# A change to a kernel

A Trainium2 kernel in raw Bass. Each change is traced through the code before it is run; then its result is given, and at the end why.

## The inputs

From the reference program:

~~~python
D_MODEL = 1024
BATCH = 1
SEQ = 256
DEPTH = 2
HEAD_DIM = 64
ROPE_THETA = 10000.0
A_Q_HEADS = 8
A_KV_HEADS = 2
A_WINDOW = 128
A_BLOCK = 128
B_Q_HEADS = 8
B_Q_RANK = 256
B_IDX_HEADS = 8
B_IDX_DIM = HEAD_DIM
B_TOPK_MAX = 256
B_QBLOCK = 128
C_HEADS = 16
C_BLOCK = 256
C_TOPK = 3
C_QCHUNK = 16
D_FF = 4 * D_MODEL
N_EVEN = (DEPTH + 1) // 2
N_ODD = DEPTH // 2
DN_ALPHA = (2 * DEPTH) ** 0.25
DN_BETA = (8 * DEPTH) ** -0.25
LN_EPS = 1e-5
RMS_EPS = 1e-6
AB_WIDTHS = (A_Q_HEADS * HEAD_DIM, A_KV_HEADS * HEAD_DIM, A_KV_HEADS * HEAD_DIM,
             B_Q_RANK, HEAD_DIM, HEAD_DIM, B_IDX_DIM, B_IDX_HEADS)
AB_IN_WIDTH = sum(AB_WIDTHS)
AB_MIX_WIDTH = (A_Q_HEADS + B_Q_HEADS) * HEAD_DIM
C_WIDTH = C_HEADS * HEAD_DIM
GRID_W = 64
NUM_MIXERS = 2
MIX_WIDTH = D_MODEL
A_HEADS = MIX_WIDTH // HEAD_DIM
A_WIN_ROWS = 8
A_WIN_COLS = 16
B_Q_HEADS_2 = MIX_WIDTH // HEAD_DIM
B_KV_HEADS = 4
B_QBLK = 128
ROPE_SECTION = HEAD_DIM // 2
PLE_DIM = 256
NORM_EPS = 1e-6
def setup_inputs(seed=0):
    out = dict(first_inputs(seed))
    for name, value in second_inputs(seed + 1).items():
        if name != "x":
            out[name + "_2"] = value
    return out
def setup_inputs(seed=0):
    import zlib
    import numpy as np
    out = dict(_drawn_inputs(seed))
    spreads = {}
    factors = {'ab_q_norm': 8.0,
     'ab_sinks': 8.0,
     'norm_g_2': 3.835,
     'a_rpb_2': 6.535,
     'b_q_norm_2': 8.0,
     'b_k_norm_2': 8.0,
     'ple_norm_g_2': 4.694}
    for name, (base, spread) in spreads.items():
        noise = np.random.default_rng([zlib.crc32(name.encode()), seed]).standard_normal(out[name].shape)
        drawn = base * np.exp(spread * noise) if base else spread * noise
        out[name] = __import__('jax').numpy.asarray(drawn.astype(out[name].dtype))
    for name, factor in factors.items():
        out[name] = (out[name] * factor).astype(out[name].dtype)
    return out
~~~

## The kernel

This version passes the check below. Parts that the changes do not touch are left out, as marked.

~~~python
from contextlib import ExitStack
import numpy as np
import concourse.bass as bass
from concourse import mybir
F32 = mybir.dt.float32
F32R = mybir.dt.float32r
BF16 = mybir.dt.bfloat16
I32 = mybir.dt.int32
U32 = mybir.dt.uint32
ALU = mybir.AluOpType
ACT = mybir.ActivationFunctionType
AX = mybir.AxisListType.X
P = 128
S = 256
T = S // P
D = 1024
KD = D // P
HD = 64
FF = 4 * D
N_SUB = 4
ALPHA = 4 ** 0.25
LN_EPS = 1e-5
# ... lines 23 to 26 left out
GRID = 64
# ... lines 28 to 33 left out
RSQRT_MAGIC = float(0x5F3759DF)
TILE = 2048
# ... lines 36 to 38 left out
RAW_SLOTS = 5
PAIRS_HELD = 3
BANDED = 4
HIGH_SLOTS = 3
# ... lines 43 to 80 left out
def make_plan(R):
    plan, tiles = [], []
# ... lines 83 to 88 stand in the diff
    summed = {}
    def tick(name, n=1):
        count[name] += n
        return count[name]
    def rows():
        return tick("rows")
    def add(kind, **k):
        plan.append({"kind": kind, **k})
        return plan[-1]
    def banks(pairs=None):
        if pairs is None:
            b = 2 * (pair[0] % 2)
            pair[0] += 1
            pairs = (b, b + 1)
        got = [(b, uses[b]) for b in pairs]
# ... lines 104 to 129 stand in the diff
        return [(b, used + 1) for it in items for b, used in it["banks"]]
    def linears(ofs, between=None):
        known = dict(cuts)
        ends = []
        own = [banks() for _ in ofs]
        pair_after = pair[0]
        for h in range(2 if ofs[0][3] > 4 else 1):
            for bk, (w, c0, width, kc, lhs, end) in zip(own, ofs):
                step = min(4, kc)
# ... lines 139 to 145 stand in the diff
                    between = None
# ... lines 147 to 151 left out
    def split_rows(src, chunks, dst, wait, affine=None, halves=(0, 1), turned=None, after=None, pairs=None):
        for half in halves:
            a = 4 * half
            n = min(4, chunks - a)
            nb = (n + 1) // 2
            if turned:
                it = turned[half]
                plan.append(it)
                it["kind"] = "turn_split"
            else:
                it = job("turn_split", pairs if chunks <= 4 else (4 + 2 * half, 5 + 2 * half), src=src, a=a, n=n, dst=dst,
                         wait=wait, affine=affine)
            if src == "x" and updated:
                it["updated"] = updated[half]
            it["banks"] = it["banks"][:nb]
            if nb == 1:
                uses[it["banks"][0][0] + 1] -= 1
            it["after"] = after or []
            it["high"] = tick("high")
# ... lines 171 to 177 stand in the diff
        it = job("gate_row", pairs, s=s, how=how, after=value)
        summed[2] = it["job"]
        return it
    def turn(cols, slots, after, wait=0, shared=0, bank=7, engine="act"):
        return add("turn", cols=cols, slots=slots, after=after, wait=wait, shared=shared, engine=engine, banks=banks((bank,)), job=tick("job"))
    def turn_all(cols, slot, after, wait, places):
# ... lines 184 to 192 left out
        held = {}
        def scores(p, turned, pairs=(2, 3)):
# ... lines 195 to 198 left out
        def values(p, after=()):
# ... lines 200 to 205 left out
    def ada_tiles(n, bank=None):
        first = count["ada"]
        tick("ada", n)
        for i in range(first, first + n):
            (s, part), k = ADA_ORDER[i // 4], i % 4
            w = R["ada_w"][s // 2, s % 2].rearrange("(k p) n -> p k n", p=P)
            view = w[:, 2 * k:2 * k + 2, part * D:(part + 1) * D]
            if (s, part) in BY_MATMUL:
                tile(view, 2, D, "product")
                if k == 0:
                    ada_bank[s, part] = banks((bank,))[0]
                it = add("ada_product", n=tiles[-1]["n"], s=s, part=part, k=2 * k, banks=[ada_bank[s, part]])
                if k == 3:
                    end = add("ada_rows", s=s, part=part, banks=[ada_bank[s, part]], products=it["n"] + 1, after=summed.get(part))
                    ada_end[s, part] = ("rows", evicted(end))
            else:
                tile(view, 2, D, "sums")
                it = add("ada_sum", n=tiles[-1]["n"], s=s, part=part, k=2 * k, after=summed.get(part) if k == 0 and (s, part) not in LATE else None)
                if k == 3:
                    ada_end[s, part] = ("sums", 2 * (it["n"] + 1))
    def columns(s, part, pairs=None):
        how, value = ada_end[s, part]
        bk = banks(pairs)
        for b, _ in bk[1:]:
            uses[b] -= 1
        it = add("columns", s=s, part=part, how=how, after=value, banks=bk[:1], job=tick("job"))
        summed[part] = it["job"]
        if part == 1:
            add("affine", s=s)
# ... lines 235 to 291 stand in the diff
        split_rows("x", KD, "ht", 0, ("vec", gain), halves=(half,))
# ... lines 293 to 298 left out
    early = [job("turn_early", (4 + 2 * half, 5 + 2 * half), src="x", a=4 * half, n=4, dst="ht", wait=0,
                 affine=("affine", 0)) for half in range(2)]
    early = [{**it, "turned": True} for it in early]
# ... lines 302 to 332 left out
    scores, probs, values = attention([("window", h // 2, h % 2, 4 + h // 4, 640 + HD * (h // 4), h) for h in range(8)]
                                      + [("sparse", 8 + h // 2, h % 2, 6, 1088, 8 + h) for h in range(8)])
# ... lines 335 to 377 left out
    values(6), probs(7)
# ... lines 379 to 392 stand in the diff
    scores, probs, values = attention([("causal", h // 2, h % 2, 8 + h // 2, 2048 + HD * h, h) for h in range(16)])
    turned = {}
    def roped(it, c0):
        add("rope", what=[(c0, 8, None, HD)], rows=rows(), after=evicted(it))
        return count["rows"]
# ... lines 398 to 405 stand in the diff
    columns(3, 0, (7,))
# ... lines 407 to 441 left out
# ... lines 442 to 457 stand in the diff
        def split(half):
# ... lines 459 to 473 left out
        for n in range(2):
            between = (lambda: x_rows(VEC_B["norm_g"] + KD, 0)) if n and i == 0 else None
            it = linear(R["ple_w_gate_2"][i], n * 512, 512, KD, "ht", ("ple", n, 2 * i + 1), between=between)
# ... lines 477 to 493 stand in the diff
    bias_rows = count["rows"]
# ... lines 495 to 536 left out
    pair[0] = 0
    kv, q0 = linears([(w, c0, 512, KD, "ht", ("tok", c0, (2, 0), 512)) for c0 in (1024, 0)], second_half)
# ... lines 539 to 544 left out
    scores, probs, values = attention([("full", h // 2, h % 2, 8 + h // 4, 1280 + HD * (h // 4), h) for h in range(16)])
# ... lines 546 to 549 left out
        first = p < 4
        turned[p] = turned[p + 1] = turn([P * p, P * (p + 1)], (p, p + 1), evicted(q0 if first else q1), q0_rows if first else q1_rows,
                                         shared=1 if first else 2)
# ... lines 553 to 578 left out
    add("final", ssq=count["ssq"], rows=tick("rows", 2))
# ... lines 580 to 595 stand in the diff
    for t in order:
        slot = min(range(RAW_SLOTS), key=lambda i: (held[i]["turn"] if held[i] else -1, i))
        filled[slot] += 1
        t["slot"], t["full"], t["old"] = slot, 16 * filled[slot], held[slot]
        held[slot] = t
    return plan, order, split, [t for t in tiles if t["kind"] == "sums"], [t for t in tiles if t["kind"] == "product"]
def block_kernel(nc, R, out, toeplitz):
    plan, order, split, sum_tiles, product_tiles = make_plan(R)
    p_after = [2 * (max(i["g"] for i in plan if i["kind"] == "probs" and i["mode"] == mode) + 1) for mode in ("near", "full")]
    with ExitStack() as ctx:
# ... lines 606 to 611 left out
        ht_hi = sb("ht_hi", [P, KD, S], F32R)
        ht_lo = sb("ht_lo", [P, KD, S], F32R)
# ... lines 614 to 619 left out
        w_hi = sb("w_hi", [P, HIGH_SLOTS, TILE], F32R)
        full = sb("full", [P, 4, 512])
        probs = sb("probs", [P, 2, 2, T, S])
        probs_t = sb("probs_t", [P, 2, 4, P])
        biased = sb("biased", [P, 2, T, S])
# ... lines 625 to 630 left out
        aff = sb("aff", [P, N_SUB + 1, 2, KD])
# ... lines 632 to 636 left out
        stats = sb("stats", [P, T, 2, 6])
        meanvar = sb("meanvar", [P, T, 2])
        ssq = sb("ssq", [P, T, 2])
        rms = sb("rms", [P, 4, 2, T])
        small = sb("small", [P, 3, 16])
        bits = sb("bits", [P, 16], U32)
        rstd = sb("rstd", [P, 16])
# ... lines 644 to 651 left out
# ... lines 652 to 657 stand in the diff
        g_row = over(near_bias, 0, "g_row", [P, D])
# ... lines 659 to 666 left out
        vec_rows = over(qkt, 4 * D, "vec_rows", [P, 2, P])
# ... lines 668 to 674 stand in the diff
        pool_b = over(biased, 2 * D, "pool_b", [P, 512])
        assert nc.lookup_mloc(near_bias).dims[1] >= 24 * D
        bank = [ctx.enter_context(nc.psum_tensor(f"bank{b}", [P, 512], F32)) for b in range(8)]
# ... lines 678 to 691 left out
        low_done = sem("low_done")
        tile_done = sem("tile_done")
        half_done = sem("half_done")
        sums_done = sem("sums_done")
        product_done = sem("product_done")
        job_done = sem("job_done")
        bank_free = [sem(f"bank_free{b}") for b in range(8)]
        high_copied = sem("high_copied")
        split_done = sem("split_done")
        scaled = sem("scaled")
        pool_rows = sem("pool_rows")
        rows_ready = sem("rows_ready")
        silu_ready = sem("silu_ready")
        affine_ready = sem("affine_ready")
# ... lines 706 to 717 left out
        probs_turned = sem("probs_turned")
# ... lines 719 to 729 left out
        ident = const("ident")
        sources = {"x": x, "xhat": u, "o": u}
        def raw_tile(t):
            return raw[:, t["slot"], 0:t["kc"] * t["cols"]]
# ... lines 734 to 740 stand in the diff
# ... lines 741 to 747 left out
        def came(engine, it, t):
            if t == 0:
                engine.wait_ge(half_done, it["half"])
            else:
                engine.wait_ge(tile_done, it["tile"] + 1)
# ... lines 753 to 776 left out
        def _(sp):
# ... lines 778 to 789 left out
            for r, t in enumerate(order):
# ... lines 791 to 800 left out
                dst = raw_tile(t).rearrange("p (k n) -> p k n", k=t["kc"])
                sp.dma_start(dst, t["view"]).then_inc(raw_in[t["slot"]], 16)
            for t in range(T):
                sp.wait_ge(rows_ready, plan[-1]["rows"] - T + t + 1)
                sp.dma_start(out[0, t * P:(t + 1) * P, :], u[:, t, :]).then_inc(out_done, 16)
# ... lines 806 to 812 stand in the diff
# ... lines 813 to 832 left out
            for s in range(N_SUB):
# ... lines 834 to 837 left out
                pool.dma_start(gate_row[:, :], R["ada_b"][s // 2, s % 2, 2 * D:3 * D].partition_broadcast(P)).then_inc(gate_in, 16)
                if s == 3:
# ... lines 840 to 848 stand in the diff
                    nc.gpsimd.tensor_tensor(x[:, t, :], x[:, t, :], b_row[:, :], ALU.add).then_inc(resid_done, 1)
            for i in range(2):
                pool.wait_ge(probs_turned, p_after[i])
# ... lines 852 to 865 left out
        def _(act):
            steps = [0]
            def link(ins):
                steps[0] += 1
                ins.then_inc(act_step, 1)
                act.wait_ge(act_step, steps[0])
            highs = [0]
            def split_high(until):
                for n in range(highs[0], min(until + 1, len(split))):
                    high_part(n)
                highs[0] = max(highs[0], until + 1)
# ... lines 877 to 884 stand in the diff
                                     accum_out=ssq[:, t, n:n + 1]).then_inc(ssq_ready, 1)
# ... lines 886 to 889 left out
            nc.scalar.activation(cs[:, 1, :], vec[:, VEC_A["c"]:VEC_A["c"] + KD], ACT.Tanh, scale=0.5).then_inc(tanh_ready, 1)
# ... lines 891 to 893 left out
            for it in plan:
# ... lines 895 to 906 left out
                elif kind == "turn_split":
# ... lines 908 to 915 left out
                    for c in range(m):
# ... lines 917 to 920 left out
                        elif it["affine"][0] == "affine":
                            ins = nc.scalar.activation(dst, ps, ACT.Identity, scale=aff[:, it["affine"][1], 0, k:k + 1],
                                                       bias=aff[:, it["affine"][1], 1, k:k + 1])
# ... lines 924 to 927 left out
# ... lines 928 to 933 stand in the diff
                    if it["after"]:
                        act.wait_ge(job_done, it["after"])
                    nc.scalar.activation(ada_sum[:, it["part"], 0:512], bank[b][:, :], ACT.Copy).then_inc(bank_free[b], 1)
                elif kind == "turn" and it["engine"] == "act":
                    b, _ = it["banks"][0]
                    a, z = it["slots"]
# ... lines 940 to 954 stand in the diff
                        nc.scalar.activation(full[:, b, :], full[:, b, :], ACT.Square).then_inc(bank_free[b], 1)
                        act.wait_ge(bank_free[b], used + 1)
                        nc.scalar.activation(hid_hi[:, it["buf"], it["c0"]:it["c0"] + 2, :],
                                             full[:, b, :].rearrange("p (c s) -> p c s", c=2), ACT.Copy).then_inc(high_copied, 1)
                    elif end[0] in ("tok", "silu"):
# ... lines 960 to 966 stand in the diff
                            if end[0] == "silu":
# ... lines 968 to 1027 left out
        def _(pe):
            def enter(banks):
                for b, used in banks:
                    if used:
                        pe.wait_ge(bank_free[b], used)
            for it in plan:
# ... lines 1034 to 1113 left out
                elif kind == "turn":
# ... lines 1115 to 1118 left out
                    if it["wait"]:
                        pe.wait_ge(rows_ready, it["wait"])
                    b, _ = it["banks"][0]
                    for c, col in enumerate(it["cols"]):
                        for t in range(T):
                            o = c * S + t * P
                            mm = nc.tensor.transpose(bank[b][:, o:o + P], tok[:, t, col:col + P], ident)
                    mm.then_inc(job_done, 1)
# ... lines 1127 to 1133 stand in the diff
                    if it["lhs"] == "ht":
                        a_hi, a_lo = ht_hi[:, :, :], ht_lo[:, :, :]
                    elif it["lhs"] == "plt":
# ... lines 1137 to 1143 stand in the diff
                            c = it["off"] + k
                            nc.tensor.matmul(dst, a_hi[:, c, rows], lo[:, k, :], start=it["first"] and k == 0, stop=False)
                            nc.tensor.matmul(dst, a_hi[:, c, rows], hi[:, k, :], start=False, stop=False)
# ... lines 1147 to 1152 stand in the diff
                    enter([(b, used)])
                    pe.wait_ge(split_done, it["cut"][0])
                    pe.wait_ge(low_done, n + 1)
                    hi, lo = views(n)
# ... lines 1157 to 1222 left out
        def _(dve):
            steps = [0]
            def link(ins):
                steps[0] += 1
                ins.then_inc(dve_step, 1)
                dve.wait_ge(dve_step, steps[0])
# ... lines 1229 to 1241 left out
            def split_low(until):
                for n in range(lows[0], min(until + 1, len(split))):
                    weight_low(n)
                lows[0] = max(lows[0], until + 1)
# ... lines 1246 to 1250 left out
            def low_part(lo, v, hi):
                nc.vector.tensor_tensor(lo, v, hi.bitcast(F32), ALU.subtract).then_inc(split_done, 1)
                cuts[0] += 1
            def rsqrt(v, n):
                y, a, b = rstd[:, 0:n], small[:, 1, 0:n], small[:, 2, 0:n]
                link(nc.vector.tensor_scalar(bits[:, 0:n], v.bitcast(U32), 1, None, ALU.logical_shift_right))
                link(nc.vector.tensor_scalar(y.bitcast(U32), bits[:, 0:n], -1.0, RSQRT_MAGIC, ALU.mult, ALU.add))
                for _ in range(3):
# ... lines 1259 to 1264 stand in the diff
                        w = nh * HD
# ... lines 1266 to 1315 left out
            for it in plan:
# ... lines 1317 to 1372 left out
                elif kind == "turn_split":
# ... lines 1374 to 1385 left out
                                ins = nc.vector.tensor_scalar(dst, ps, aff[:, it["affine"][1], 0, k:k + 1], aff[:, it["affine"][1], 1, k:k + 1],
                                                              ALU.mult, ALU.add)
# ... lines 1388 to 1398 left out
                    dve.wait_ge(high_copied, it["high"])
                    low_part(lo_all[:, c0:c0 + m, :], full[:, b % 4, 0:m * S].rearrange("p (c s) -> p c s", c=m), hi_all[:, c0:c0 + m, :])
                elif kind == "turn" and it["engine"] == "dve":
                    b, _ = it["banks"][0]
# ... lines 1403 to 1417 stand in the diff
                        dve.wait_ge(bank_free[b], used + 1)
                        hi = hid_hi[:, it["buf"], it["c0"] + 2:it["c0"] + 4, :]
# ... lines 1420 to 1422 left out
                        dve.wait_ge(high_copied, it["high"])
# ... lines 1424 to 1426 left out
                    elif end[0] == "y_ln":
# ... lines 1428 to 1434 stand in the diff
                            link(nc.vector.scalar_tensor_tensor(u[:, t, cols], x[:, t, cols], ALPHA, tmp_a[:, :], ALU.mult, ALU.add))
# ... lines 1436 to 1441 left out
                    elif end[0] == "y_rms":
                        cols = slice(end[1] * 512, (end[1] + 1) * 512)
                        for t, (b, used) in enumerate(it["banks"]):
                            came(dve, it, t)
                            nc.vector.tensor_tensor(x[:, t, cols], bank[b][:, :], x[:, t, cols], ALU.add).then_inc(bank_free[b], 1)
                            dve.wait_ge(bank_free[b], used + 1)
                    elif end[0] == "ple":
                        cols = slice(end[1] * 512, (end[1] + 1) * 512)
                        for t, (b, used) in enumerate(it["banks"]):
                            dve.wait_ge(bank_free[b], used + 1)
                            link(nc.vector.scalar_tensor_tensor(tmp_a[:, :], full[:, 2 * end[1] + t, :], 1.0, tok[:, t, cols], ALU.add, ALU.mult))
# ... lines 1453 to 1466 stand in the diff
                    nc.vector.tensor_tensor(x[:, 0, :], x[:, 0, :], b_row[:, :], ALU.add).then_inc(first_rows, 1)
                    dve.wait_ge(first_rows, 1)
                elif kind in ("rms", "final"):
                    dve.wait_ge(ssq_ready, it["ssq"])
# ... lines 1471 to 1631 left out
    arrays, rows = {}, {}
# ... lines 1633 to 1635 left out
        rows[name] = nc.dram_tensor(f"in_{name}", a.shape, mybir.dt.from_np(a.dtype), kind="ExternalInput").ap()
# ... lines 1637 to 1643 left out
~~~

## The check

Each version is built for the chip and then run in the instruction-level simulator with its race detector on. The run must end, and the outputs must be finite and agree with the reference within bounds. A version can fail by a data race, a semaphore race, a deadlock, NaN or inf, wrong values, a read of memory that it has not written, or a refusal by the build. The simulator fills memory that was never written with NaN and refuses most reads of bytes that still belong to an earlier tile.

## Change 1, to the kernel above

~~~diff
--- before.py
+++ after.py
@@ -83,6 +83,7 @@
     count = {"split": 0, "ada": 0, "sums": 0, "product": 0, "job": 0, "rows": 0, "cut": 0, "pair": 0, "index": 0, "gated": 0, "ssq": 0, "high": 0, "x": 0, "half": 0}
     cuts = {}
     uses = [0] * 8
+    rows_of = {}
     cut_of = {}
     pair = [0]
     updated = {}
@@ -104,26 +105,37 @@
         for b in pairs:
             uses[b] += 1
         return got
-    def tile(view, kc, cols, kind):
-        tiles.append({"view": view, "kc": kc, "cols": cols, "kind": kind, "n": tick(kind) - 1})
+    def tile(view, kc, cols, kind, spare=False, look=2):
+        tiles.append({"view": view, "kc": kc, "cols": cols, "kind": kind, "n": tick(kind) - 1, "spare": spare, "look": look,
+                      "turned": 2 * sum(i["kind"] == "probs" for i in plan)})
         return tiles[-1]["n"]
+    def again(n):
+        t = next(t for t in tiles if t["kind"] == "split" and t["n"] == n)
+        tiles.remove(t)
+        tiles.append(t)
     def job(kind, pairs=None, **k):
         return add(kind, banks=banks(pairs), job=tick("job"), **k)
     def linear(w, c0, width, kc, lhs, end, between=None):
         return linears([(w, c0, width, kc, lhs, end)], between)[0]
     def opened(w, c0, width, kc, lhs, end, pairs=None):
-        held = []
+        held, own = [], {}
         step = min(4, kc)
         v = w.rearrange("(k p) n -> p k n", p=P)
-        def emit(h, ahead=None):
-            if h == 0:
+        def emit(h, ahead=None, ts=(0, 1), cut=None, spare=False, look=2, ends=True):
+            if not held:
                 held.extend(banks(pairs))
-            n = tile(v[:, h * step:(h + 1) * step, c0:c0 + width], step, width, "split")
+            if h not in own:
+                own[h] = tile(v[:, h * step:(h + 1) * step, c0:c0 + width], step, width, "split", spare, look)
+            elif ts == (1,):
+                again(own[h])
             last = h == kc // step - 1
-            it = add("tokens", tile=n, kc=step, width=width, lhs=lhs, off=h * step, banks=held, first=h == 0, last=last,
-                     cut=cuts[lhs][h], enter=h == 0, half=tick("half"), ahead_by=ahead)
-            if last:
+            it = add("tokens", tile=own[h], kc=step, width=width, lhs=lhs, off=h * step, banks=held, first=h == 0, last=last,
+                     cut=cut or cuts[lhs][h], enter=h == 0, ahead_by=ahead, ts=ts)
+            if 0 in ts:
+                it["half"] = tick("half")
+            if last and ends:
                 it["end"] = end
+                it["ends"] = ts if ends is True else ends
             return it
         return emit
     def evicted(*items):
@@ -139,7 +151,7 @@
                 v = w.rearrange("(k p) n -> p k n", p=P)
                 n = tile(v[:, h * step:(h + 1) * step, c0:c0 + width], step, width, "split")
                 last = h == kc // step - 1
-                it = add("tokens", tile=n, kc=step, width=width, lhs=lhs, off=h * step, banks=bk,
+                it = add("tokens", tile=n, kc=step, width=width, lhs=lhs, off=h * step, banks=bk, ts=(0, 1), ends=(0, 1),
                          first=h == 0, last=last, cut=(cuts if len(ofs) > 1 else known)[lhs][h], enter=h == 0, half=tick("half"))
                 if between:
                     between()
@@ -171,7 +183,7 @@
             place = it["banks"][0][0] % 4
             it["emptied"] = cut_of.get(place, 0)
             tick("cut", nb)
-            cut_of[place] = count["cut"]
+            cut_of[place] = cut_of[(place + 1) % 4] = count["cut"]
             cuts[dst] = (count["cut"] if a == 0 else cuts[dst][0], count["cut"])
     def gate_row(s, pairs=None):
         how, value = ada_end[s, 2]
@@ -235,57 +247,132 @@
     def mlp(layer, end):
         w1 = R["mlp_w1"][layer].rearrange("(k p) n -> p k n", p=P)
         w2 = R["mlp_w2"][layer].rearrange("(k p) n -> p k n", p=P)
-        yb = {n: banks((4 + 2 * n, 5 + 2 * n)) for n in range(2)}
+        yb = {}
         hid_cut = {}
-        enter = {0: True, 1: True}
-        need = cuts["ht"]
-        def up(g, ada=()):
+        parted = {}
+        def ended(it, bk):
+            it["end"] = "hidden"
+            it["high"] = tick("high")
+            it["emptied"] = max(cut_of.get(b, 0) for b, _ in bk)
+            tick("cut", 2)
+            for b, _ in bk:
+                cut_of[b] = count["cut"]
+        def entered(s):
+            bk = banks((0, 1))
+            two = [tile(w1[:, :, h * 256:(h + 1) * 256], KD, 256, "split", h == 1) for h in range(2)]
+            def part(t):
+                for h in range(2):
+                    if t:
+                        again(two[h])
+                    it = add("up_tokens", tile=two[h], h=h, t=t, banks=bk, cut=cuts["ht", t], ahead_by=1 if h == t else 0 if t == 0 else 1)
+                    if t == 0:
+                        it["half"] = tick("half")
+                it["end"] = "biased"
+            across(s, 0, (4, 5), ("act", "act"))
+            norm_ln(s - 1, 1)
+            if layer < 2:
+                ada_tiles(1, 7)
+            part(0)
+            across(s, 1, (4, 5), ("act", "dve"))
+            if layer < 2:
+                ada_tiles(1, 7)
+            part(1)
+            pair[0] = 1
+            return [(b, used + 1) for b, used in bk]
+        def up(g, ada=(), copied=None):
             for j in range(2):
+                if copied and j == 0:
+                    continue
                 bk = banks()
                 for h in range(2):
                     c0 = g * 1024 + j * 512 + h * 256
                     n = tile(w1[:, :, c0:c0 + 256], KD, 256, "split")
-                    it = add("hidden", tile=n, half=h, banks=bk, cut=need, buf=g % 2, c0=4 * j)
+                    it = add("hidden", tile=n, half=h, banks=bk, cut=cuts["ht"], buf=g % 2, c0=4 * j)
                     if 2 * j + h in ada:
                         ada_tiles(1)
-                it["end"] = "hidden"
-                it["high"] = tick("high")
-                it["emptied"] = cut_of.get(bk[0][0], 0)
-                tick("cut", 2)
-                cut_of[bk[0][0]] = count["cut"]
+                    if copied and h == 0:
+                        over = add("turn_hidden", after=copied, banks=banks((0, 1)), buf=0, c0=0, job=tick("job"))
+                        ended(over, over["banks"])
+                ended(it, bk)
             hid_cut[g] = count["cut"]
         def down(g, ada=()):
             for n in range(2):
+                if g == 0:
+                    yb[n] = banks((4 + 2 * n, 5 + 2 * n))
                 for h in range(2):
                     k0 = g * 8 + h * 4
-                    t = tile(w2[:, k0:k0 + 4, n * 512:(n + 1) * 512], 4, 512, "split")
-                    it = add("tokens", tile=t, kc=4, width=512, lhs=("hid", g % 2), off=h * 4, banks=yb[n],
+                    t = tile(w2[:, k0:k0 + 4, n * 512:(n + 1) * 512], 4, 512, "split", look=4 if (g, n, h) == (3, 0, 1) else 2)
+                    if g == 3 and n == 1:
+                        parted[h] = (t, k0)
+                        continue
+                    it = add("tokens", tile=t, kc=4, width=512, lhs=("hid", g % 2), off=h * 4, banks=yb[n], ts=(0, 1),
                              first=g == 0 and h == 0, last=g == 3 and h == 1, cut=hid_cut[g], enter=g == 0 and h == 0, half=tick("half"))
                     if 2 * n + h in ada:
                         ada_tiles(1)
-                if g == 3:
-                    it["end"] = ("y_ln", n, 2 * layer + 1)
+                if g == 3 and n == 0:
+                    it["end"], it["ends"] = ("y_ln", n, 2 * layer + 1), (0, 1)
+            if g < 3:
+                return
+            for t in range(T):
+                for h in range(2):
+                    if t:
+                        again(parted[h][0])
+                    it = add("tokens", tile=parted[h][0], kc=4, width=512, lhs=("hid", 1), off=h * 4, banks=yb[1], ts=(t,),
+                             first=False, last=h == 1, cut=hid_cut[3], enter=False, ahead_by=3 if (t, h) == (0, 0) else 2 if h == 0 else 1)
+                    if t == 0:
+                        it["half"] = tick("half")
+                it["end"], it["ends"] = ("y_ln", 1, 2 * layer + 1), (t,)
+                if t == 0:
+                    norm_ln(2 * layer + 1, 0)
         each = (0, 1, 2, 3)
         if layer == 0:
-            up(0)
+            up(0, copied=entered(1))
             gate_row(1)
-            up(1), down(0, each), up(2), down(1, each), up(3)
+            up(1, (3,)), down(0, each), up(2, (3,)), down(1, each), up(3, (1, 3))
             columns(2, 0)
             columns(2, 1)
-            down(2, each), down(3, each)
-            ada_tiles(4, 3)
+            down(2, each), down(3)
         else:
-            up(0)
+            up(0, copied=entered(3))
             gate_row(3)
             add("bias_table", rows=rows(), part=1)
             up(1), down(0), up(2), down(1), up(3), down(2), down(3)
-    def norm_ln(s):
-        it = add("ln", s=s)
-        it["rows"] = tick("rows", 2)
-        return it["rows"]
-    def turned_rows(wait, s):
-        split_rows("xhat", KD, "ht", wait, ("affine", s))
-        next(i for i in plan if i["kind"] == "ln" and i["s"] == s - 1)["cut"] = count["cut"]
+    def norm_ln(s, t):
+        rows_of[s, t] = add("ln", s=s, t=t, rows=rows())
+    def across(s, t, places, engines):
+        for half in range(2):
+            it = add("turn_rows", s=s, t=t, a=4 * half, banks=banks((places[half],)), job=tick("job"), wait=rows_of[s - 1, t]["rows"],
+                     engine=engines[half])
+            place = places[half] % 4
+            it["emptied"] = cut_of.get(place, 0)
+            if it["engine"] == "act":
+                it["high"] = tick("high")
+            cut_of[place] = tick("cut")
+        cuts["ht", t] = (count["cut"] - 1, count["cut"])
+        cuts["ht"] = cuts["ht", t]
+        if t == 1:
+            for i in range(T):
+                rows_of[s - 1, i]["cut"] = count["cut"]
+    def last_tiles(s):
+        y[0](1, 3, look=3)
+        y[1](1, 2, ts=(0,))
+        norm_ln(s, 0)
+        y[1](1, 2, ts=(1,))
+        ada_tiles(2, 7)
+    def halves(first, s, extra, ends=True):
+        across(s, 0, (0, 1), ("act", "act"))
+        if extra:
+            ada_tiles(2, 3)
+        norm_ln(s - 1, 1)
+        first(0, 1, ts=(0,), cut=cuts["ht", 0][0])
+        early = first(1, 0, ts=(0,), cut=cuts["ht", 0][1], spare=True, ends=ends)
+        across(s, 1, (4, 5), ("act", "dve"))
+        if extra:
+            ada_tiles(2, 3)
+        first(0, 1, ts=(1,))
+        late = first(1, 1, ts=(1,), ends=(1,) if ends else (0, 1))
+        late["half"] = early["half"]
+        return late
     def norm_rms(i):
         add("rms", ssq=count["ssq"], i=i)
     def x_rows(gain, half):
@@ -379,14 +466,8 @@
     y[1](0)
     o_last = values(7)
     split_rows("o", KD, "ht", 0, halves=(1,), after=evicted(o_last))
-    y[0](1)
-    y[1](1)
-    ada_tiles(4, 7)
-    r = norm_ln(0)
-    turned_rows(r, 1)
+    last_tiles(0)
     mlp(0, None)
-    r = norm_ln(1)
-    turned_rows(r, 2)
     w = R["c_w_in"][0]
     q, k, v = ([opened(w, c0 + j * 512, 512, KD, "ht", ("tok", c0 + j * 512, scale, 512), None if j == 0 and c0 < 2 * D else (0, 1))
                 for j in range(2)] for c0, scale in ((0, -SCALE), (D, 1.0), (2 * D, 1.0)))
@@ -398,8 +479,7 @@
     def turn_pair(p, items, wait):
         turned[p] = turn([P * p, D + P * p], (p, 8 + p), evicted(*items), wait)
     pair[0] = 0
-    q[0](0)
-    q0 = q[0](1)
+    q0 = halves(q[0], 2, True)
     roped(q0, 0)
     k[0](0)
     k0 = k[0](1)
@@ -442,16 +522,8 @@
     y[1](0)
     o_last = values(7)
     split_rows("o", KD, "ht", 0, halves=(1,), after=evicted(o_last))
-    y[0](1)
-    y[1](1)
-    ada_tiles(4, 7)
-    r = norm_ln(2)
-    turned_rows(r, 3)
+    last_tiles(2)
     mlp(1, None)
-    last_rows = norm_ln(3)
-    def stream_rows():
-        add("resid", s=3)
-        tick("ssq", 4)
     def out_rows(i, steps, col):
         w = R[("a" if i == 0 else "b") + "_w_out_2"][0]
         y = [opened(w, n * 512, 512, KD, "ht", ("y_rms", n), (2 * n, 2 * n + 1)) for n in range(2)]
@@ -477,17 +549,16 @@
             it["x"] = tick("x", 2)
             updated[n] = ("x", it["x"])
             tick("ssq", 2)
-    split_rows("xhat", KD, "ht", last_rows, ("affine", 4))
     w = R["a_w_in_2"][0]
     q, k, v = ([opened(w, c0 + j * 512, 512, KD, "ht", ("tok", c0 + j * 512, (0, 0), 512), None if j == 0 and c0 < 2 * D else (0, 1))
                 for j in range(2)] for c0 in (0, D, 2 * D))
     g = [opened(w, 3 * D + j * 512, 512, KD, "ht", ("silu", 3 * D + j * 512, (0, 1), 512, j), (0, 1)) for j in range(2)]
     scores, probs, values = attention([("near", h // 2, h % 2, 8 + h // 2, 2048 + HD * h, h) for h in range(16)])
     pair[0] = 0
-    q[0](0)
-    stream_rows()
-    q0 = q[0](1)
-    norm_rms(0)
+    q0 = halves(q[0], 4, False, ends=False)
+    plan.insert(len(plan) - 1, {"kind": "resid", "s": 3})
+    tick("ssq", 4)
+    plan.insert(len(plan) - 1, {"kind": "rms", "ssq": count["ssq"], "i": 0})
     k[0](0)
     k0 = k[0](1)
     add("bias_table", rows=rows(), part=0)
@@ -580,16 +651,25 @@
     ordered = [i for i in plan if i["kind"] not in ("ada_sum", "ada_product", "ada_rows", "affine", "columns")]
     for it, after in zip(ordered, ordered[1:]):
         if "tile" in it:
-            late = after["kind"] in ("turn_split", "ln", "index")
+            late = after["kind"] in ("turn_split", "ln", "index", "turn_rows")
             it["ahead"] = it["tile"] + (1 if late else 2) if it.get("ahead_by") is None else it["tile"] + it["ahead_by"]
     assert count["ada"] == 12 * N_SUB
     split = [t for t in tiles if t["kind"] == "split"]
-    order = tiles[:8] + split[:2]
+    given = [tiles[:8] + split[:2], 2]
     for t in tiles[8:]:
         if t["kind"] != "split":
-            order.append(t)
-        elif t["n"] + 2 < len(split):
-            order.append(split[t["n"] + 2])
+            given[0].append(t)
+            continue
+        until = min(max(given[1], t["n"] + t["look"] + 1), len(split))
+        given[0].extend(split[given[1]:until])
+        given[1] = until
+    order = given[0]
+    highs, spares = [], []
+    for t in split:
+        mine = spares if t["spare"] else highs
+        n = 1 if t["spare"] else HIGH_SLOTS
+        t["high"], t["prior"] = (HIGH_SLOTS if t["spare"] else len(mine) % n), mine[-n]["n"] if len(mine) >= n else None
+        mine.append(t)
     for i, t in enumerate(tiles):
         t["turn"] = i
     held, filled = [None] * RAW_SLOTS, [0] * RAW_SLOTS
@@ -652,6 +732,7 @@
         smask = sb("smask", [P, T, S], BF16)
         def over(owner, offset, name, shape, dt=F32):
             return nc.alloc_sbuf_tensor_at(name, shape, dt, offset=nc.lookup_mloc(owner).addr + offset)
+        w_spare = over(probs, 0, "w_spare", [P, TILE], F32R)
         w_lo = over(raw, 0, "w_lo", [P, RAW_SLOTS, TILE], F32R)
         hid_hi = over(tok, 0, "hid_hi", [P, 2, KD, S], F32R)
         hid_lo = over(tok, 2 * KD * S * 4, "hid_lo", [P, 2, KD, S], F32R)
@@ -668,7 +749,7 @@
         early_consts = over(qkt, 8 * D, "early_consts", [P, N_CONST - N_KEPT])
         ax = over(near_bias, 8 * D, "ax", [P, 2, 2, T, HD])
         angle = over(biased, 0, "angle", [P, 3, T, HD])
-        junk = over(probs, 4 * D, "junk", [P, 512])
+        junk = over(biased, 0, "junk", [P, 512])
         g_final = over(near_bias, 0, "g_final", [P, D])
         p_rows = over(probs, 0, "p_rows", [P, T, S])
         pool_a = over(biased, 0, "pool_a", [P, 512])
@@ -734,7 +815,8 @@
         def split_parts(n):
             t = split[n]
             size = t["kc"] * t["cols"]
-            return w_hi[:, n % HIGH_SLOTS, 0:size], w_lo[:, t["slot"], 0:size]
+            high = w_spare if t["spare"] else w_hi[:, t["high"], :]
+            return high[:, 0:size], w_lo[:, t["slot"], 0:size]
         def views(n):
             return [v.rearrange("p (k n) -> p k n", k=split[n]["kc"]) for v in split_parts(n)]
         def source(it, t, c):
@@ -806,7 +888,7 @@
             sp.wait_ge(out_done, 16 * T)
         @block.gpsimd
         def _(pool):
-            norms = [i for i in plan if i["kind"] == "ln"]
+            norms = {(i["s"], i["t"]): i for i in plan if i["kind"] == "ln"}
             tables = [i["rows"] for i in plan if i["kind"] == "bias_table"]
             def bias_rows():
                 nc.gpsimd.memset(rpb_rows[:, :, :], 0.0).then_inc(pool_step, 1)
@@ -840,9 +922,8 @@
                     bias_rows()
                 pool.wait_ge(row_in, 32 * (s + 1))
                 for t in range(0 if s < 3 else 1, T):
-                    pool.wait_ge(rows_ready, norms[s]["rows"] - T + t + 1)
-                    if "cut" in norms[s]:
-                        pool.wait_ge(split_done, norms[s]["cut"])
+                    pool.wait_ge(rows_ready, norms[s, t]["rows"])
+                    pool.wait_ge(split_done, norms[s, t]["cut"])
                     nc.gpsimd.tensor_tensor(x[:, t, :], u[:, t, :], g_row[:, :], ALU.mult).then_inc(pool_step, 1)
                     pool_steps[0] += 1
                     pool.wait_ge(pool_step, pool_steps[0])
@@ -877,8 +958,10 @@
             def high_part(n):
                 t = split[n]
                 act.wait_ge(raw_in[t["slot"]], t["full"])
-                if n >= HIGH_SLOTS:
-                    act.wait_ge(tile_done, n - HIGH_SLOTS + 1)
+                if t["prior"] is not None:
+                    act.wait_ge(tile_done, t["prior"] + 1)
+                if t["spare"]:
+                    act.wait_ge(probs_turned, t["turned"])
                 nc.scalar.activation(split_parts(n)[0], raw_tile(t), ACT.Copy).then_inc(high_done, 1)
             def squares(t, n):
                 nc.scalar.activation(junk[:, :], x[:, t, n * 512:(n + 1) * 512], ACT.Square,
@@ -928,6 +1011,20 @@
                     act.wait_ge(bank_free[b], used + 1)
                     nc.scalar.activation(hi, full[:, b % 4, 0:m * S].rearrange("p (c s) -> p c s", c=m), ACT.Copy)\
                         .then_inc(high_copied, 1)
+                elif kind == "turn_rows" and it["engine"] == "act":
+                    b, used = it["banks"][0]
+                    act.wait_ge(job_done, it["job"])
+                    act.wait_ge(affine_ready, it["s"] + 1)
+                    if it["emptied"]:
+                        act.wait_ge(split_done, it["emptied"])
+                    for c in range(4):
+                        k = it["a"] + c
+                        ins = nc.scalar.activation(full[:, b % 4, c * P:(c + 1) * P], bank[b][:, c * P:(c + 1) * P], ACT.Identity,
+                                                   scale=aff[:, it["s"], 0, k:k + 1], bias=aff[:, it["s"], 1, k:k + 1])
+                    ins.then_inc(bank_free[b], 1)
+                    act.wait_ge(bank_free[b], used + 1)
+                    nc.scalar.activation(ht_hi[:, it["a"]:it["a"] + 4, it["t"] * P:(it["t"] + 1) * P],
+                                         full[:, b % 4, :].rearrange("p (c s) -> p c s", c=4), ACT.Copy).then_inc(high_copied, 1)
                 elif kind == "ada_rows":
                     b, _ = it["banks"][0]
                     act.wait_ge(product_done, it["products"])
@@ -940,15 +1037,22 @@
                     act.wait_ge(job_done, it["job"])
                     nc.scalar.activation(qkt[:, a:z + 1:z - a, :], bank[b][:, :].rearrange("p (c s) -> p c s", c=2), ACT.Copy)\
                         .then_inc(bank_free[b], 1)
-                elif kind in ("tokens", "hidden"):
-                    n = it["tile"]
-                    split_high(it["ahead"])
+                elif kind in ("tokens", "hidden", "up_tokens", "turn_hidden"):
+                    if kind != "turn_hidden":
+                        split_high(it["ahead"])
                     end = it.get("end")
                     if end is None:
                         continue
-                    if end == "hidden":
+                    if end == "biased":
+                        b, _ = it["banks"][it["t"]]
+                        came(act, it, it["t"])
+                        nc.scalar.activation(biased[:, it["t"], :, :].rearrange("p a s -> p (a s)"), bank[b][:, :], ACT.Copy).then_inc(bank_free[b], 1)
+                    elif end == "hidden":
                         b, used = it["banks"][0]
-                        act.wait_ge(tile_done, n + 1)
+                        if kind == "hidden":
+                            act.wait_ge(tile_done, it["tile"] + 1)
+                        else:
+                            act.wait_ge(job_done, it["job"])
                         if it["emptied"]:
                             act.wait_ge(split_done, it["emptied"])
                         link(nc.scalar.activation(full[:, b, :], bank[b][:, :], ACT.Relu))
@@ -960,7 +1064,8 @@
                         c0, scale, width = end[1:4]
                         if isinstance(scale, tuple):
                             act.wait_ge(rms_ready, scale[0] + 1)
-                        for t, (b, used) in enumerate(it["banks"]):
+                        for t in it["ends"]:
+                            b, used = it["banks"][t]
                             came(act, it, t)
                             value = rms[:, scale[0], scale[1], t:t + 1] if isinstance(scale, tuple) else scale
                             ins = nc.scalar.activation(tok[:, t, c0:c0 + width], bank[b][:, 0:width], ACT.Copy, scale=value)
@@ -1127,7 +1232,7 @@
                 elif kind == "tokens":
                     n = it["tile"]
                     if it["enter"]:
-                        enter(it["banks"])
+                        enter([it["banks"][t] for t in it["ts"]])
                     pe.wait_ge(split_done, it["cut"])
                     pe.wait_ge(low_done, n + 1)
                     hi, lo = views(n)
@@ -1137,7 +1242,8 @@
                         a_hi, a_lo = plt_hi[:, :, :], plt_lo[:, :, :]
                     else:
                         a_hi, a_lo = hid_hi[:, it["lhs"][1], :, :], hid_lo[:, it["lhs"][1], :, :]
-                    for t, (b, _) in enumerate(it["banks"]):
+                    for t in it["ts"]:
+                        b, _ = it["banks"][t]
                         dst = bank[b][:, 0:it["width"]]
                         for k in range(it["kc"]):
                             rows = slice(t * P, (t + 1) * P)
@@ -1147,6 +1253,38 @@
                             mm = nc.tensor.matmul(dst, a_lo[:, c, rows], hi[:, k, :], start=False,
                                                   stop=it["last"] and k == it["kc"] - 1)
                         mm.then_inc(tile_done if t else half_done, 1)
+                elif kind == "turn_rows":
+                    enter(it["banks"])
+                    pe.wait_ge(rows_ready, it["wait"])
+                    b, _ = it["banks"][0]
+                    for c in range(4):
+                        k = it["a"] + c
+                        mm = nc.tensor.transpose(bank[b][:, c * P:(c + 1) * P], u[:, it["t"], k * P:(k + 1) * P], ident)
+                    mm.then_inc(job_done, 1)
+                elif kind == "up_tokens":
+                    n, t, h = it["tile"], it["t"], it["h"]
+                    if h == 0:
+                        enter([it["banks"][t]])
+                    pe.wait_ge(low_done, n + 1)
+                    hi, lo = views(n)
+                    dst = bank[it["banks"][t][0]][:, h * 256:(h + 1) * 256]
+                    rows = slice(t * P, (t + 1) * P)
+                    for k in range(KD):
+                        if k % 4 == 0:
+                            pe.wait_ge(split_done, it["cut"][k // 4])
+                        nc.tensor.matmul(dst, ht_hi[:, k, rows], lo[:, k, :], start=k == 0, stop=False)
+                        nc.tensor.matmul(dst, ht_hi[:, k, rows], hi[:, k, :], start=False, stop=False)
+                        mm = nc.tensor.matmul(dst, ht_lo[:, k, rows], hi[:, k, :], start=False, stop=k == KD - 1)
+                    mm.then_inc(tile_done if t else half_done, 1)
+                elif kind == "turn_hidden":
+                    enter(it["after"])
+                    enter(it["banks"])
+                    for c in range(4):
+                        b, _ = it["banks"][c // 2]
+                        for t in range(T):
+                            o = (c % 2) * S + t * P
+                            mm = nc.tensor.transpose(bank[b][:, o:o + P], biased[:, t, c // 2, (c % 2) * P:(c % 2 + 1) * P], ident)
+                    mm.then_inc(job_done, 1)
                 elif kind == "hidden":
                     n = it["tile"]
                     b, used = it["banks"][it["half"]]
@@ -1259,6 +1397,14 @@
                     link(nc.vector.tensor_tensor(a, y, y, ALU.mult))
                     link(nc.vector.scalar_tensor_tensor(b, a, -0.5, v, ALU.mult, ALU.mult))
                     link(nc.vector.scalar_tensor_tensor(y, b, 1.5, y, ALU.add, ALU.mult))
+            def rsqrt_one(y, v):
+                t = small[:, 1, 0:1]
+                link(nc.vector.tensor_scalar(bits[:, 0:1], v.bitcast(U32), 1, None, ALU.logical_shift_right))
+                link(nc.vector.tensor_scalar(y.bitcast(U32), bits[:, 0:1], -1.0, RSQRT_MAGIC, ALU.mult, ALU.add))
+                for less in (3.0, 12.0, 768.0):
+                    link(nc.vector.scalar_tensor_tensor(t, y, v, y, ALU.mult, ALU.mult))
+                    link(nc.vector.scalar_tensor_tensor(y, t, -less, y, ALU.add, ALU.mult))
+                link(nc.vector.tensor_scalar(y, y, -1.0 / 8192, None, ALU.mult))
             def rope(it, cos, sin, groups, half, tiles=range(T)):
                 for n, (col, nh, dup, step) in enumerate(it["what"]):
                     for t in tiles:
@@ -1403,15 +1549,35 @@
                     a, z = it["slots"]
                     dve.wait_ge(job_done, it["job"])
                     nc.vector.tensor_copy(qkt[:, a:z + 1:z - a, :], bank[b][:, :].rearrange("p (c s) -> p c s", c=2)).then_inc(bank_free[b], 1)
-                elif kind in ("tokens", "hidden"):
-                    n = it["tile"]
-                    split_low(it["ahead"])
+                elif kind == "turn_rows":
+                    b, used = it["banks"][0]
+                    cols = slice(it["t"] * P, (it["t"] + 1) * P)
+                    hi, lo = (v[:, it["a"]:it["a"] + 4, cols] for v in (ht_hi, ht_lo))
+                    v2 = full[:, b % 4, :].rearrange("p (c s) -> p c s", c=4)
+                    if it["engine"] == "act":
+                        dve.wait_ge(high_copied, it["high"])
+                    else:
+                        dve.wait_ge(job_done, it["job"])
+                        for c in range(4):
+                            k = it["a"] + c
+                            ins = nc.vector.tensor_scalar(full[:, b % 4, c * P:(c + 1) * P], bank[b][:, c * P:(c + 1) * P],
+                                                          aff[:, it["s"], 0, k:k + 1], aff[:, it["s"], 1, k:k + 1], ALU.mult, ALU.add)
+                        ins.then_inc(bank_free[b], 1)
+                        dve.wait_ge(bank_free[b], used + 1)
+                        link(nc.vector.tensor_copy(hi, v2))
+                    low_part(lo, v2, hi)
+                elif kind in ("tokens", "hidden", "up_tokens", "turn_hidden"):
+                    if kind != "turn_hidden":
+                        split_low(it["ahead"])
                     end = it.get("end")
-                    if end is None:
+                    if end is None or end == "biased":
                         continue
                     if end == "hidden":
                         b, used = it["banks"][1]
-                        dve.wait_ge(tile_done, n + 1)
+                        if kind == "hidden":
+                            dve.wait_ge(tile_done, it["tile"] + 1)
+                        else:
+                            dve.wait_ge(job_done, it["job"])
                         v2 = full[:, b, :].rearrange("p (c s) -> p c s", c=2)
                         link(nc.vector.tensor_scalar(full[:, b, :], bank[b][:, :], 0.0, None, ALU.max))
                         nc.vector.tensor_tensor(full[:, b, :], full[:, b, :], full[:, b, :], ALU.mult).then_inc(bank_free[b], 1)
@@ -1428,7 +1594,8 @@
                         if end[2]:
                             dve.wait_ge(resid_done, T * end[2])
                         cols = slice(end[1] * 512, (end[1] + 1) * 512)
-                        for t, (b, used) in enumerate(it["banks"]):
+                        for t in it["ends"]:
+                            b, used = it["banks"][t]
                             came(dve, it, t)
                             nc.vector.tensor_tensor(tmp_a[:, :], bank[b][:, :], gate_row[:, cols], ALU.mult).then_inc(bank_free[b], 1)
                             dve.wait_ge(bank_free[b], used + 1)
@@ -1453,14 +1620,12 @@
                             nc.vector.tensor_tensor(x[:, t, cols], x[:, t, cols], tmp_a[:, :], ALU.add).then_inc(x_ready, 1)
                             dve.wait_ge(x_ready, it["x"] - T + t + 1)
                 elif kind == "ln":
-                    for t in range(T):
-                        link(nc.vector.bn_aggr(meanvar[:, t, :], stats[:, t, :, :]))
-                    link(nc.vector.tensor_scalar(small[:, 0, 0:T], meanvar[:, :, 1], LN_EPS, None, ALU.add))
-                    rsqrt(small[:, 0, 0:T], T)
-                    for t in range(T):
-                        nc.vector.tensor_scalar(u[:, t, :], u[:, t, :], meanvar[:, t, 0:1], rstd[:, t:t + 1],
-                                                ALU.subtract, ALU.mult).then_inc(rows_ready, 1)
-                        dve.wait_ge(rows_ready, it["rows"] - T + t + 1)
+                    t = it["t"]
+                    link(nc.vector.bn_aggr(meanvar[:, t, :], stats[:, t, :, :]))
+                    link(nc.vector.tensor_scalar(small[:, 0, 0:1], meanvar[:, t, 1:2], LN_EPS, None, ALU.add))
+                    rsqrt_one(rstd[:, 0:1], small[:, 0, 0:1])
+                    nc.vector.tensor_scalar(u[:, t, :], u[:, t, :], meanvar[:, t, 0:1], rstd[:, 0:1], ALU.subtract, ALU.mult).then_inc(rows_ready, 1)
+                    dve.wait_ge(rows_ready, it["rows"])
                 elif kind == "resid":
                     dve.wait_ge(row_in, 32 * (it["s"] + 1))
                     link(nc.vector.tensor_tensor(x[:, 0, :], u[:, 0, :], g_row[:, :], ALU.mult))
~~~

### Trace

1. Hunks in order.
 - `rows_of`; `tile` gains `spare`, `look`, `turned`; `again` moves a tile to the end of the list; `opened.emit` gains `ts` and `ends`.
 - `linears` sets `ts`/`ends`; `turn_split` records `cut_of` for two `full` places.
 - `mlp`: `entered` (banks 0,1 and 4,5; `biased`), `turn_hidden`, a parted last `down`, moved ada tiles.
 - `norm_ln` per row tile; `across`, `last_tiles`, `halves`; `resid` and `rms` inserted before the last token job.
 - DMA order by `look`; high slots with one spare; `w_spare` over `probs`; `junk` moved from `probs` to `biased`.
 - Pool waits per (s, t); new ACT, PE and DVE branches; `rsqrt_one`.

2. Counters under split jobs. PE does `mm.then_inc(tile_done if t else half_done, 1)`. In `last_tiles` with tiles n, n+1, the order is n (both), n+1 t0, n+1 t1, so `tile_done` rises in tile order. In `entered`, n+2 t0, n+3 t0, n+2 t1, n+3 t1 again gives n+2 before n+3. `half` is ticked only for jobs with t=0, in plan order. A t=1 job has no `half`, but `came` uses `tile` there. With `ends=False`, `late` evicts t=0 using `late["half"] = early["half"]`. The counts agree.

3. High slots. `y[0](1,3)` makes ACT cast up to n+3. Ordinary tiles n, n+1, n+2 rotate over three slots; n+2 has prior n-1, already issued on PE. n+3 is spare. Next, n+4 has prior n and is asked for at the `h==1,t==1` job. At the hidden job n+4, n+5 and n+6 wait for n+1 and n+2, both ahead of it on PE. In `down(3)`, p0 asks for p0+3, which is the next spare; its ordinary neighbour p0+2 waits for p0-1. No cycle here.

4. Raw slots. `look=3` at n gives n+2, n+3; the five slots then hold n-1..n+3 at most, displacing finished tiles. `again` moves n+2 and n+3 behind the four ada tiles, so those displace n-1, n, n+1 and then the first ada tile. The third ada job comes after n+1 is finished on PE. In `down(3)`, `look=4` at p0-1 gives p0+1..p0+3, the last displacing p0-2; p0-1 stays held. The ada tiles then displace p0-1, p0, p0+1 and the first ada tile. The DMA queue can always advance.

5. Ada count. Layer 0 after `entered`: up(1) 1, down 4, up(2) 1, down 4, up(3) 2, down 4 = 16, then 4 in `halves`, bank 3. The old count was 16 + 4. The bank-7 group is 2 + 1 + 1. Groups of four keep their alignment, so `banks((None,))` does not newly arise. `columns(2, ·)` now follows 12 such tiles instead of 8.

6. `w_spare`: 2048 × 4 = 8192 bytes, exactly `probs`. Its writer waits `act.wait_ge(probs_turned, t["turned"])`, two per earlier probs job, matching `p_after`'s factor, and for the earlier spare tile. Could a later softmax overwrite it too soon? Scores depend on q tokens, behind its readers on PE, and the Trainium skill's TensorE page says matmuls complete in program order. `p_rows` shares the bytes; the visible pool wait on `p_after[0]` falls after the near attention, past the last spare use, though the load itself is left out.

7. `up_tokens` in PSUM: one bank per t, h=0 columns 0..255 complete before h=1 starts. The Trainium skill's PSUM page says a first matmul clears the whole bank's bits, not data. Since h=0's accumulation is over, nothing is lost. ACT copies the whole bank only after the h=1 job's `half` or `tile`.

8. `turn_hidden`: `enter(it["after"])` waits for both copies into `biased`; flat column `(c//2)*256 + (c%2)*128` is 128c. Output offset `(c % 2) * S + t * P` matches the two-chunk hidden layout. Its `high` and two cuts are ticked between hidden h=0 and h=1, the order both engines execute. Bank pair (2,3) is open meanwhile, so (0,1) is disjoint.

9. `across`: PE waits for its row's `rows_ready`; ACT waits for `emptied`, then writes `full[b % 4]`. Places are 0 and 1 for banks 0,1 and 4,5 alike. On the DVE half, no `emptied` wait stands; the earlier readers of `full[:,1]` are the DVE's own low part and ACT's high copy, the latter covered by `dve.wait_ge(high_copied, it["high"])`. The linked steps of `ln` come between the DVE's own low part and this write, and the read-after-write steps carry `bank_free` and `link`. `ht` writes touch only the columns of t, after transposes queued behind all old `ht` readers.

10. Banks in `halves`: bank 0 and 1 hold the t=0 transposes, then q[0]. `enter([it["banks"][t] for t in it["ts"]])` runs for t=0 and again for t=1 with counts past the transposes' eviction. That closes the reuse.

11. `rsqrt_one`: (vy²-3)y = -2y₁; with 12 it becomes 16y₂; with 768 it becomes -8192y₃; the final factor is -1/8192. Right value, and every step is linked.

12. Pool and `u`. `norms[s, t]["cut"]` is set by `across(s+1, 1)` for s = 0..3. The next `y_ln` rewrites `u` only after `resid_done`, itself after those cuts, so the transposes have read `u`. Whether left-out pool lines index the old list cannot be seen.

13. `resid` and `rms` now precede `late`. DVE waits in `rms` for ACT's squares; those need row 0 from the DVE and row 1 from pool, whose cut was produced earlier. PE already has both q tiles. ACT's eviction in `late` waits `rms_ready` 1, produced before DVE reaches `late`. No circular wait.

14. `junk` over `biased` bytes 0..2047 also overlaps `pool_a` and `angle`. At the squares for `resid`, `biased`'s last readers were the PE transposes whose `job_done` ACT awaited. Near scores follow `rms`, which waited for all squares. For the squares after the gated projection, pool's use of `pool_a` and the writer of `angle` are left out. The printed lines show no unordered pair, yet this remains the least visible overlap.

15. Weighing: slots, counters, banks and arithmetic close on printed lines. The riskiest new access is `w_spare` in `probs`, closed by the `probs_turned` wait; `junk` beside `pool_a` is the residual doubt and would show as a data race. The forecast is a pass.

Verdict before the run: it passes the check (chance of passing: 70 in 100).

### Result

The version passed the check. It also gave the right result on a Trainium2 chip.

## Why change 1 passed

A near version read memory that it had not written, or went out of bounds:

~~~text
RuntimeError: Attempt to read data for sbuf tensor w_spare_49 (id: 49) accessed memory that's potentially conflicting with
  - junk_66 (line 734, 
~~~

From that version to this one:

~~~diff
--- before.py
+++ after.py
@@ -750,5 +750,5 @@
         ax = over(near_bias, 8 * D, "ax", [P, 2, 2, T, HD])
         angle = over(biased, 0, "angle", [P, 3, T, HD])
-        junk = over(probs, 4 * D, "junk", [P, 512])
+        junk = over(biased, 0, "junk", [P, 512])
         g_final = over(near_bias, 0, "g_final", [P, D])
         p_rows = over(probs, 0, "p_rows", [P, T, S])
~~~

The weakest place is the life of `w_spare`, laid `over(probs, 0, ...)` for 2048 fp32, bytes 0 to 8191 of each partition. In `halves` the spare high part of q's second tile is read twice: by `early` (`ts=(0,)`) and by `late` (`ts=(1,)`). The hunk puts "resid" and "rms" into the plan just before `late`. Their squares, on ACT, write `junk[:, :]`, and no printed wait makes those writes follow the PE reads of `late`.

The line that keeps this right is `junk = over(biased, 0, "junk", [P, 512])`. The near version differs only there: `over(probs, 4 * D, ...)` puts `junk` at bytes 4096 to 6143, inside `w_spare`. Its run stopped on a read of `w_spare` that conflicts with `junk`; the message does not name the instruction, which is likely a matmul of `late`. A wait for readers already issued would not help, since `late` needs the same bytes again.

In `biased`, the transposes of `turn_hidden` are the last printed readers, and ACT has waited for their `job_done`. The `probs_turned` wait in `high_part` guards the other edge, the earlier probabilities. The deciding rule is the checker's ban on reading bytes that belong to another tile, shown by the message; the overlap itself follows from the code.

The trace in hindsight. The outcome was reached, but the closure is incomplete: step 6 guards `w_spare` against earlier probabilities, a later softmax and `p_rows`, and does not ask about the scratch that shared `probs` before. Step 14 examines `junk` only in its new home, so why it had to leave `probs` is missing. Step 15 names `w_spare` as riskiest and credits the `probs_turned` wait, which orders the write of the spare and not the squares between its two reads. Steps 6, 12 and 14 rest partly on left-out lines (the load of `p_rows`, other pool code, `pool_a` and the writer of `angle`). The pass settles those doubts for the checker; the version also gave the right result on the chip.

To carry over. When a buffer laid over another is read twice, list every other alias of those bytes and check for a write by any of them between its fill and its last read, including scratch outputs whose values nobody uses.
